# A change to a kernel

A Trainium2 kernel in raw Bass. Each change is traced through the code before it is run; then its result is given, and at the end why.

## The inputs

From the reference program:

~~~python
D_MODEL = 1024
BATCH = 1
SEQ = 512
DEPTH = 1
DEC_BATCH = 8
DEC_SEQ = 4
PAST_LEN = 1024
PAGE_SIZE = 128
NSA_HEADS = 16
NSA_GROUPS = 4
NSA_HPG = NSA_HEADS // NSA_GROUPS
NSA_DK = D_MODEL // NSA_HEADS
CMP_BLOCK = 32
CMP_STRIDE = 16
CMP_HID = 4 * NSA_DK
SEL_BLOCK = 64
N_SEL = 16
WINDOW = 512
FORCE_BONUS = 1e4
N_KV_SLOTS = 4
DIFF_HEADS = 8
DIFF_DD = D_MODEL // (2 * DIFF_HEADS)
DIFF_DV = 2 * DIFF_DD
D_FF = 4 * D_MODEL
NUM_BUCKETS = 32
MAX_DISTANCE = 128
Q_BLOCK = 128
EPS = 1e-6
NEG_INF = -1e30
TINY = 1e-30
SPLIT_SIZES = (NSA_HEADS * NSA_DK, 6 * NSA_GROUPS * NSA_DK, 3 * NSA_HEADS,
               2 * DIFF_HEADS * DIFF_DD, 2 * DIFF_HEADS * DIFF_DD, DIFF_HEADS * DIFF_DV,
               D_MODEL, D_MODEL)
SPLIT_POINTS = tuple(int(v) for v in np.cumsum(SPLIT_SIZES)[:-1])
N_IN = int(sum(SPLIT_SIZES))
kernel_name = "nsa_diffattn_gated_hybrid_step"
~~~

The reference program's inputs, by name, type and shape:

~~~text
x_prompt: float32 [1, 512, 1024]
x_sample: float32 [8, 4, 1024]
cache_nsa_kv: float32 [1, 80, 128, 4, 4, 64]
cache_diff_kv: float32 [1, 80, 128, 2, 8, 128]
cache_nsa_win: float32 [1, 8, 512, 2, 4, 64]
page_table: int32 [8, 8]
rel_bias_table: float32 [32, 24]
attn_norm: float32 [1, 1024]
w_in: float32 [1, 1024, 7728]
nsa_q_gain: float32 [1, 64]
nsa_k_gain: float32 [1, 64]
cmp_pe_k: float32 [1, 32, 64]
cmp_w1_k: float32 [1, 2048, 256]
cmp_w2_k: float32 [1, 256, 64]
cmp_pe_v: float32 [1, 32, 64]
cmp_w1_v: float32 [1, 2048, 256]
cmp_w2_v: float32 [1, 256, 64]
diff_q_gain: float32 [1, 64]
diff_k_gain: float32 [1, 64]
lambda_q1: float32 [1, 64]
lambda_k1: float32 [1, 64]
lambda_q2: float32 [1, 64]
lambda_k2: float32 [1, 64]
diff_subln: float32 [1, 128]
w_o: float32 [1, 1024, 1024]
mlp_norm: float32 [1, 1024]
w_up: float32 [1, 1024, 4096]
w_down: float32 [1, 4096, 1024]
~~~

## The kernel

This version passes the check below. Parts that the changes do not touch are left out, as marked.

~~~python
import math
from contextlib import ExitStack
import numpy as np
import concourse.bass as bass
from concourse import mybir
from concourse.alu_op_type import AluOpType as ALU
F32 = mybir.dt.float32
F32R = mybir.dt.float32r
I32 = mybir.dt.int32
ACT = mybir.ActivationFunctionType
AX = mybir.AxisListType
P = 128
D_MODEL = 1024
SEQ = 512
DEC_B, DEC_T = 8, 4
N_DEC = DEC_B * DEC_T
TOKENS = SEQ + N_DEC
PAST = 1024
PAGE = 128
N_PAGES = PAST // PAGE
HEADS, GROUPS, DK = 16, 4, 64
HPG = HEADS // GROUPS
KVW = GROUPS * DK
CMP_BLOCK, CMP_STRIDE, CMP_HID = 32, 16, 256
SEL_BLOCK = 64
# ... lines 26 to 35 left out
KT = D_MODEL // P
QT = SEQ // P
TT = QT + 1
CW = 512
# ... lines 40 to 43 left out
class Chain:
    def __init__(self, eng, sem, base=0):
        self.eng, self.sem, self.base, self.n = eng, sem, base, 0
    def __call__(self, ins):
        self.n += 1
        ins.then_inc(self.sem, 1)
        self.eng.wait_ge(self.sem, self.base + self.n)
class Space:
# ... lines 52 to 54 left out
    def sb(self, name, shape, dt=F32):
        return self.ctx.enter_context(self.nc.sbuf_tensor(f"{self.stage}_{name}", shape, dt))
    def ps(self, name, shape):
        return self.ctx.enter_context(self.nc.psum_tensor(f"{self.stage}_{name}", shape, F32))
    def sem(self, name):
        self.sems.append(self.nc.alloc_semaphore(f"{self.stage}_{name}"))
        return self.sems[-1]
# ... lines 62 to 65 left out
    return bass.AP(tensor=ap.tensor, offset=ap.offset, ap=[[0, n]] + [list(x) for x in ap.ap][-1:])
Q_N, KV_N, G_N = 0, 1024, 2560
Q_D, K_D, V_D, GA, GB = 2608, 3632, 4656, 5680, 6704
CHUNKS = (
# ... lines 70 to 77 left out
NC = len(CHUNKS)
def project(nc, d):
    with ExitStack() as ctx:
        s = Space(nc, ctx, "pj")
        x = s.sb("x", [P, TT, D_MODEL])
        xh = s.sb("xh", [P, KT, SEQ], F32R)
        xl = s.sb("xl", [P, KT, SEQ], F32R)
        xf = s.sb("xf", [P, 2, CW])
        xsam = s.sb("xsam", [P, KT, N_DEC])
        ident = s.sb("ident", [P, P])
# ... lines 88 to 97 left out
        sq = s.sb("sq", [P, 2, CW])
        stat = s.sb("stat", [P, 2, 3, 8])
# ... lines 100 to 103 left out
        ps = s.ps("ps", [P, TT, CW])
        pt = s.ps("pt", [P, 2, CW])
        ssum_set = s.sem("ssum_set")
        gains_in, table_in, heads_in = s.sem("gains_in"), s.sem("table_in"), s.sem("heads_in")
        x_in = [s.sem(f"x_in{t}") for t in range(TT)]
        x_sq, x_rstd, x_scaled = s.sem("x_sq"), s.sem("x_rstd"), s.sem("x_scaled")
        x_turned, x_copied, x_hi, x_ready = s.sem("x_turned"), s.sem("x_copied"), s.sem("x_hi"), s.sem("x_ready")
# ... lines 111 to 117 left out
        squared, summed, rooted = s.sem("squared"), s.sem("summed"), s.sem("rooted")
        y_ready = s.sem("y_ready")
        stored = [s.sem(f"stored{k}") for k in range(3)]
        dve_step, act_step = s.sem("dve_step"), s.sem("act_step")
        block = ctx.enter_context(nc.Block())
        rows = lambda t: P if t < QT else N_DEC
        units = [(c, t) for c in range(NC + 1) for t in (QT, *range(QT))]
        def dests(c, t):
            name, at = (CHUNKS[c][2], CHUNKS[c][3]) if c < NC else ("g", 0)
# ... lines 127 to 144 left out
        def _(sp):
# ... lines 146 to 167 left out
            for n, (c, t) in enumerate(units):
                if t == QT and c + 2 < NC:
                    sp.wait_ge(tile_done, TT * c + 1)
                    at = CHUNKS[c + 2][0]
# ... lines 172 to 185 left out
        def _(act):
# ... lines 187 to 213 left out
            for n, (c, t) in enumerate(units):
# ... lines 215 to 227 left out
                if kind == "gate":
                    act.wait_ge(tile_done, n + 1)
                    if n >= 3:
                        act.wait_ge(stored[n % 3], store_level[n - 3])
# ... lines 232 to 236 left out
        def _(dve):
            step = Chain(dve, dve_step)
            for t in range(TT):
                nc.vector.nop().then_inc(bank_free[t], 1)
            nc.vector.nop().then_inc(w_split, 1)
# ... lines 242 to 258 left out
            for k in range(KT):
                if k + 1 < KT:
                    gained(k + 1)
                dve.wait_ge(x_hi, k + 1)
                nc.vector.tensor_tensor(xl[:, k, :], xf[:, k % 2, :], xh[:, k, :].bitcast(F32),
                                        ALU.subtract).then_inc(x_ready, 1)
# ... lines 265 to 269 left out
            for j in range(4):
                dve.wait_ge(bias_mm, j + 1)
                nc.vector.tensor_copy(brow[:, 389 * j:389 * (j + 1)], ps[0:24, j, 0:389]).then_inc(bias_row, 1)
            def split(c):
                dve.wait_ge(w_hi, c + 1 if c >= 2 else 1)
                nc.vector.tensor_tensor(wl[:, c % 2, :, :], w[:, c % 2, :, :], wh[:, c % 2, :, :].bitcast(F32),
                                        ALU.subtract).then_inc(w_split, 1)
            split(1)
            dve.wait_ge(w_hi, 2)
            nc.vector.tensor_tensor(wgl[:], wg[:], wgh[:].bitcast(F32), ALU.subtract).then_inc(gates_split, 1)
# ... lines 280 to 283 left out
            for n, (c, t) in enumerate(units):
# ... lines 285 to 287 left out
                if kind != "gate":
                    dve.wait_ge(tile_done, n + 1)
                    if n >= 3:
                        dve.wait_ge(stored[k], store_level[n - 3])
                if kind in ("query", "key", "key_value"):
# ... lines 293 to 295 left out
                    dve.wait_ge(squared, n_sq + 1)
                    nc.vector.tensor_reduce(stat[0:a, m, 0, 0:g], sq[0:a, m, 0:b].rearrange("p (g e) -> p g e", e=DK),
                                            AX.X, ALU.add).then_inc(summed, 1)
                    dve.wait_ge(summed, 2 * n_sq + 1)
                    nc.vector.tensor_scalar(stat[0:a, m, 0, 0:g], stat[0:a, m, 0, 0:g], 1.0 / DK, EPS,
                                            ALU.mult, ALU.add).then_inc(summed, 1)
                    if kind == "key_value":
                        raw = (slice(0, P), slice(KVW, CW)) if t < QT else (slice(64, P), slice(0, P))
                        nc.vector.tensor_copy(y[raw[0], k, raw[1]], ps[raw[0], t, raw[1]]).then_inc(dve_step, 1)
                        step.n += 1
                    dve.wait_ge(rooted, n_sq + 1)
                    step(nc.vector.reciprocal(stat[0:a, m, 2, 0:g], stat[0:a, m, 1, 0:g]))
                    row = {"q": 0, "qd": 1, "diff": 2, "nsa": 3, "win": 3}[CHUNKS[c][2]]
# ... lines 309 to 316 left out
                elif kind == "plain":
                    nc.vector.tensor_copy(y[:, k, 0:cols], ps[:, t, 0:cols]).then_inc(bank_free[t], 1)
# ... lines 319 to 321 left out
        def _(pool):
            pool.wait_ge(first_hi, 1)
            nc.gpsimd.tensor_tensor(wl[:, 0, :, :], w[:, 0, :, :], wh[:, 0, :, :].bitcast(F32), ALU.subtract).then_inc(first_split, 1)
        @block.tensor
        def _(pe):
            pe.wait_ge(table_in, 32)
            pe.wait_ge(mask_row, 1)
            for j in range(4):
                pe.matmul(ps[0:24, j, 0:389], tab[:], hot[:, 389 * j:389 * (j + 1)], start=True, stop=True).then_inc(bias_mm, 1)
            pe.wait_ge(gains_in, 16 * 2)
            pe.wait_ge(x_scaled, TT)
            for k in range(KT):
                if k >= 2:
                    pe.wait_ge(x_copied, k - 1)
                for t in range(QT):
                    ins = pe.transpose(pt[:, k % 2, P * t:P * (t + 1)], x[:, t, P * k:P * (k + 1)], ident[:])
                ins.then_inc(x_turned, 1)
            pe.wait_ge(x_copied, KT)
            for k in range(KT):
                ins = pe.transpose(pt[:, 0, N_DEC * k:N_DEC * (k + 1)], x[0:N_DEC, QT, P * k:P * (k + 1)],
                                   ident[0:N_DEC, 0:N_DEC])
# ... lines 343 to 345 left out
            def chunk(u, c, width, hi, lo, raw):
                pe.wait_ge(bank_free[QT], c + 1)
                for k in range(KT):
                    for j in range(4 if width == CW else 1):
                        n = P if width == CW else width
                        ins = pe.matmul(ps[32 * j:32 * j + 32, QT, 0:n], xsam[:, k, :], raw(k)[:, n * j:n * (j + 1)],
                                        start=k == 0, stop=k == KT - 1)
                ins.then_inc(tile_done, 1)
                for t in range(QT):
                    pe.wait_ge(bank_free[t], c + 1)
                    for k in range(KT):
                        xk = slice(P * t, P * (t + 1))
                        pe.matmul(ps[:, t, 0:width], xh[:, k, xk], hi(k), start=k == 0, stop=False)
                        pe.matmul(ps[:, t, 0:width], xh[:, k, xk], lo(k), start=False, stop=False)
                        ins = pe.matmul(ps[:, t, 0:width], xl[:, k, xk], hi(k), start=False, stop=k == KT - 1)
# ... lines 361 to 364 left out
            with pe.Fori(0, NC // 2) as i:
                for u in range(2):
                    pe.wait_ge(w_split, 2 * i + u + 1)
                    full(u, 2 * i + u)
            pe.wait_ge(w_split, NC)
            full(0, NC - 1)
            pe.wait_ge(gates_split, 1)
            chunk(0, NC, 48, lambda k: wgh[:, k, :], lambda k: wgl[:, k, :], lambda k: wg[:, k, :])
def bucket_of(dist):
    exact = BUCKETS // 2
    if dist < exact:
        return dist
    return min(exact + int(math.log(dist / exact) / math.log(MAX_DIST / exact) * (BUCKETS - exact)), BUCKETS - 1)
def bucket_hot():
    hot = np.zeros((BUCKETS + 1, BROW), np.float32)
    for i in range(BROW):
        dist = BTOP - i
        hot[BUCKETS if dist < 0 else bucket_of(dist), i] = 1.0
    return hot
CH = 64
# ... lines 385 to 636 stand in the diff
def lambda_steps(nc, dve, act_exp_done, lam, lv, step, ready):
    for j in range(2):
        step(nc.vector.tensor_tensor(lv[:, j, :], lv[:, 2 * j, :] if j == 0 else lv[:, 2, :],
                                     lv[:, 1, :] if j == 0 else lv[:, 3, :], ALU.mult))
    nc.vector.tensor_reduce(lam[:, 1:3], lv[:, 0:2, :], AX.X, ALU.add).then_inc(ready, 1)
    dve.wait_ge(act_exp_done, 1)
    step(nc.vector.tensor_tensor(lam[:, 0:1], lam[:, 2:3], lam[:, 1:2], ALU.subtract))
    step(nc.vector.tensor_scalar(lam[:, 0:1], lam[:, 0:1], -LAM_INIT, None, ALU.add))
def prompt_attention(nc, d):
    with ExitStack() as ctx:
        s = Space(nc, ctx, "pa")
        q = s.sb("q", [P, 2, QT, HPG * DK])
        ks = s.sb("ks", [P, 2, QT, 2, DK])
        kw = s.sb("kw", [P, 2, QT, 2, DK])
        kc = s.sb("kc", [CHP, 2, 2, DK])
        vs = s.sb("vs", [P, 2, QT, DK])
        vw = s.sb("vw", [P, 2, QT, DK])
        vc = s.sb("vc", [CHP, 2, DK])
        strip = s.sb("strip", [P, 2, HPG, STRIP])
# ... lines 656 to 663 left out
        kc_t = s.sb("kc_t", [P, CHP])
# ... lines 665 to 675 left out
        ident = s.sb("ident", [P, P])
# ... lines 677 to 679 left out
        ps_s = s.ps("ps_s", [P, 4, CW])
        ps_t = s.ps("ps_t", [P, 2, CW])
        ps_o = s.ps("ps_o", [P, 2, CW])
        consts_in, begun, begun_keys = s.sem("consts_in"), s.sem("begun"), s.sem("begun_keys")
# ... lines 684 to 686 left out
        scores_mm, scored, probs, turned, values_mm = (
            s.sem(n) for n in ("scores_mm", "scored", "probs", "turned", "values_mm"))
        p_copied = [s.sem(f"p_copied{k}") for k in range(2)]
        combined, step_sem, lam_dot, lam_exp = s.sem("combined"), s.sem("dve_step"), s.sem("lam_dot"), s.sem("lam_exp")
# ... lines 691 to 696 left out
        NU, NM = HP * QT * 3, HP * QT
        N_BASE, M_BASE = DHEADS * DU, DHEADS * DM
        G_LOADS, H_LOADS = 12, 4
        class Unit:
            def __init__(self, lhs, rhs, bias, width, values, out, clamp, m, br, nbr):
                self.lhs, self.rhs, self.bias, self.width, self.values, self.out = lhs, rhs, bias, width, values, out
                self.clamp, self.m, self.br, self.nbr = clamp, m, br, nbr
        HALF = [slice(DK * x, DK * (x + 1)) for x in range(2)]
        def group_units(u, m0):
            out = []
            for hp in range(HP):
                for t in range(QT):
# ... lines 709 to 711 left out
                    first = P * (QT - 1 - t)
# ... lines 713 to 730 left out
        def _(sp):
            sp.dma_start(ident[:], d["ident"]).then_inc(consts_in, 16)
            for j, name in enumerate(("lambda_q1", "lambda_k1", "lambda_q2", "lambda_k2")):
                sp.dma_start(lv[:, j, :], spread(d[name], P)).then_inc(consts_in, 16)
            sp.dma_start(gain[:], spread(d["diff_subln"], P)).then_inc(consts_in, 16)
            def tok(ap):
                return ap.rearrange("(t p) c -> p t c", p=P)
            def load_group(g, u):
# ... lines 739 to 747 left out
                for dst, src in pairs:
                    sp.dma_start(dst, src).then_inc(g_in[u], 16)
            def load_head(h, u):
                cols = lambda slot: bass.ds(h * P + slot * 1024, P)
                for dst, src in ((dq[:, u, :, :], tok(d["qd"][0:SEQ, cols(0)])), (dk[:, u, :, :], tok(d["diff_p"][:, cols(0)])),
                                 (dv[:, u, :, :], tok(d["diff_p"][:, cols(1)])),
                                 (dstrip[:, u, :], d["toep"][bass.ds(h + HEADS, 1), :, 0:SEQ].rearrange("h p x -> (h p) x"))):
                    sp.dma_start(dst, src).then_inc(h_in[u], 16)
# ... lines 756 to 774 left out
        def _(pool):
# ... lines 776 to 778 left out
            step = Chain(pool, pool_step)
# ... lines 780 to 788 left out
            nc.gpsimd.nop().then_inc(o_sq, 1)
            pool.wait_ge(window_kept, 16)
        @block.tensor
        def _(pe):
# ... lines 793 to 824 left out
            def turn(x, j, n):
                for a in range(2):
                    pe.wait_ge(probs, 2 * n + a + 1)
                    pe.wait_ge(p_copied[a], n + 1)
                    for k, v in enumerate(x.values):
                        r = v.shape[0]
                        ins = pe.transpose(ps_t[0:r, a, P * k:P * (k + 1)], sc[:, j % 4, a, P * k:P * k + r], ident[:])
                    ins.then_inc(turned, 1)
# ... lines 833 to 842 left out
            def run(units, n0, m0, setup):
                for j in range(len(units) + 3):
                    setup(j)
                    if j < len(units):
                        scores(units[j], j, n0 + j)
                    if 2 <= j < len(units) + 2:
                        turn(units[j - 2], j - 2, n0 + (j - 2))
                    if j >= 3:
                        values(units[j - 3], j - 3, n0 + (j - 3), m0)
# ... lines 852 to 865 left out
        def _(act):
            act.wait_ge(lam_dot, 1)
            nc.scalar.activation(lam[:, 1:3], lam[:, 1:3], ACT.Exp).then_inc(lam_exp, 1)
            def exps(x, j, n):
                for a in range(2):
                    act.wait_ge(scored, 2 * n + a + 5)
                    nc.scalar.activation(sc[:, j % 4, a, 0:x.width], sc[:, j % 4, a, 0:x.width], ACT.Exp, scale=-1.0,
                                         bias=nmax[:, j % 4, a:a + 1], accum_out=rsum[:, x.m % 8, a, x.br:x.br + 1]
# ... lines 874 to 879 left out
            def run(units, n0, setup):
                for j in range(len(units) + 2):
                    setup(j)
                    if j < len(units):
                        exps(units[j], j, n0 + j)
                    if j >= 2:
                        copy(units[j - 2], j - 2, n0 + (j - 2))
# ... lines 887 to 902 left out
        def _(dve):
# ... lines 904 to 910 left out
            step = Chain(dve, step_sem)
# ... lines 912 to 956 left out
            def run(units, n0, setup, scale, combine):
                LAG = 4
                for j in range(len(units) + LAG):
                    setup(j)
                    if j < len(units):
                        score(units[j], j, n0 + j)
                    if 2 <= j < len(units) + 2:
                        copy(units[j - 2], j - 2, n0 + (j - 2))
                    if 3 <= j < len(units) + 3 and units[j - 3].br == units[j - 3].nbr - 1:
                        scale(units[j - 3], n0 + (j - 3))
                    if j >= LAG:
                        x = units[j - LAG]
                        if x.br == x.nbr - 1:
                            combine(x, n0 + (j - LAG))
# ... lines 971 to 993 left out
            step = Chain(dve, step_sem, done)
# ... lines 995 to 1001 left out
ROWS = P // 2
NCOL = PAST + DEC_T
CMPS = ROWS
# ... lines 1005 to 1019 left out
        half, dh = (r // 32) % 2, (r % 32) // DEC_T
# ... lines 1021 to 1029 left out
def decode_attention(nc, d):
    with ExitStack() as ctx:
# ... lines 1032 to 1064 left out
        pg = s.sb("pg", [CMPS, P])
# ... lines 1066 to 1069 left out
        table = s.sb("table", [1, DEC_B * N_PAGES], I32)
        ident = s.sb("ident", [P, P])
# ... lines 1072 to 1079 left out
        consts_in, table_in, b_ready, begun, begun_pe = (
            s.sem(n) for n in ("consts_in", "table_in", "b_ready", "begun", "begun_pe"))
# ... lines 1082 to 1088 left out
        turned, scores_mm, scored = s.sem("turned"), s.sem("scores_mm"), s.sem("scored")
# ... lines 1090 to 1096 left out
        step_sem, lam_dot, lam_exp = s.sem("dve_step"), s.sem("lam_dot"), s.sem("lam_exp")
# ... lines 1098 to 1102 left out
        N = len(STEPS)
        assert N % 3 == 0
        EVEN, ODD = (N + 1) // 2, N // 2
        AT = {x: k for k, x in reversed(list(enumerate(STEPS)))}
# ... lines 1107 to 1113 left out
        TURN_CREDIT = N
# ... lines 1115 to 1135 left out
        def _(sp):
# ... lines 1137 to 1153 left out
            with sp.Fori(0, PAIRS) as i:
                def page(b, k):
# ... lines 1156 to 1183 left out
                def load_k(k):
                    first = N * i + AT["dif", k - 2, 3] + 1 + TURN_CREDIT if k >= 2 else N * i + AT["dif", k + 6, 3] + 1
# ... lines 1186 to 1201 left out
        def _(pool):
            with pool.Fori(0, PAIRS) as i:
# ... lines 1204 to 1210 left out
                for b in range(2):
                    for half in range(2):
                        at = ROWS * b + 32 * half + 16 * half
# ... lines 1214 to 1222 left out
        def _(pe):
# ... lines 1224 to 1226 left out
            def turn(i, j):
# ... lines 1228 to 1277 left out
            def multiply(i, j):
# ... lines 1279 to 1282 left out
                if kind in ("sel", "win", "sel_n", "win_n", "cmp", "dif", "dif_n"):
                    bank, at = score_place(kind, k)
# ... lines 1285 to 1528 left out
def finish(nc, d):
    with ExitStack() as ctx:
# ... lines 1531 to 1545 left out
        ident = s.sb("ident", [P, P])
# ... lines 1547 to 1549 left out
        ps = s.ps("ps", [P, 8, CW])
        h_in, consts_in = s.sem("h_in"), s.sem("consts_in")
# ... lines 1552 to 1554 left out
        merged, turned, t_hi, t_lo = s.sem("merged"), s.sem("turned"), s.sem("t_hi"), s.sem("t_lo")
# ... lines 1556 to 1560 left out
        step_sem, zeroed, y_zeroed, second_part = (s.sem(n) for n in ("dve_step", "zeroed", "y_zeroed", "second_part"))
        block = ctx.enter_context(nc.Block())
        rows = lambda t: P if t < QT else N_DEC
        units = [(t, k) for t in range(TT) for k in range(2)]
        NO = 4
        NU = HALF // 256
# ... lines 1567 to 1579 left out
            def load(n):
                if n >= 2:
                    sp.wait_ge(w_split, n - 1)
                src, k = piece(n)
                sp.dma_start(w[:, n % 2, :].rearrange("p (k c) -> p k c", k=k), src).then_inc(w_in[n % 2], 16)
# ... lines 1585 to 1627 left out
            def high_parts(u):
                t, k = units[u % len(units)]
                act.wait_ge(turned, u + 1)
                nc.scalar.activation(th[:, 4 * k:4 * k + 4, P * t:P * t + rows(t)],
                                     ps[:, 6 + u % 2, 0:4 * rows(t)].rearrange("p (k c) -> p k c", k=4),
                                     ACT.Copy).then_inc(t_hi, 1)
# ... lines 1634 to 1678 left out
            def low_parts(u):
                t, k = units[u % len(units)]
                dve.wait_ge(t_hi, u + 1)
                view = (slice(None), slice(4 * k, 4 * k + 4), slice(P * t, P * t + rows(t)))
                nc.vector.tensor_tensor(tl[view], ps[:, 6 + u % 2, 0:4 * rows(t)].rearrange("p (k c) -> p k c", k=4),
                                        th[view].bitcast(F32), ALU.subtract).then_inc(t_lo, 1)
# ... lines 1685 to 1770 left out
            def turn(u):
                t, k = units[u % len(units)]
                pe.wait_ge(merged, u + 1)
                if u >= 2:
                    pe.wait_ge(t_lo, u - 1)
                n = rows(t)
                src = places[u % 4] if u < len(units) else places[u % 2]
                for j in range(4):
                    ins = pe.transpose(ps[:, 6 + u % 2, n * j:n * (j + 1)], src[0:n, 0, P * j:P * (j + 1)],
                                       ident[0:n, 0:n])
                ins.then_inc(turned, 1)
# ... lines 1782 to 1879 left out
    for source, (name, shape) in VIEWS.items():
# ... lines 1881 to 1884 left out
    for name, shape in SCRATCH.items():
        d[name] = nc.dram_tensor(f"scratch_{name}", shape, F32, kind="Internal").ap()
    for name, shape, _ in OUTPUTS:
# ... lines 1888 to 1891 left out
~~~

## The check

Each version is built for the chip and then run in the instruction-level simulator with its race detector on. The run must end, and the outputs must be finite and agree with the reference within bounds. A version can fail by a data race, a semaphore race, a deadlock, NaN or inf, wrong values, a read of memory that it has not written, or a refusal by the build. The simulator fills memory that was never written with NaN and refuses most reads of bytes that still belong to an earlier tile.

## Change 1, to the kernel above

~~~diff
--- before.py
+++ after.py
@@ -385,252 +385,350 @@
 CHP = SEQ // CMP_STRIDE
 JP = CMP_STRIDE // 2
 CHUNKS_PER_PAGE = PAGE // CMP_STRIDE
-XW = GROUPS * P + 2
+PAGES_AT_ONCE = 2 * N_PAGES
+GW = P + PAGES_AT_ONCE
 def compress(nc, d):
     with ExitStack() as ctx:
         s = Space(nc, ctx, "cm")
         raw = s.sb("raw", [P, 2, CMP_STRIDE, 2 * KVW])
-        laid = s.sb("laid", [P, 2, GROUPS, CMP_STRIDE * DK])
-        xh = s.sb("xh", [P, JP, XW], F32R)
-        xl = s.sb("xl", [P, JP, XW], F32R)
+        xh = s.sb("xh", [P, 2, JP // 2, GROUPS, GW], F32R)
+        xl = s.sb("xl", [P, 2, JP // 2, GROUPS, GW], F32R)
+        laid = s.sb("laid", [P, 2, GROUPS, JP * DK])
         w1h = s.sb("w1h", [P, 2, 2 * JP, CMP_HID], F32R)
         w1l = s.sb("w1l", [P, 2, 2 * JP, CMP_HID], F32R)
         w2 = s.sb("w2", [P, 2, 2, DK])
         pe_t = s.sb("pe_t", [P, 2, 2 * JP])
-        pe_row = s.sb("pe_row", [1, 4 * P])
+        pe_rows = s.sb("pe_rows", [P, 4 * P])
         pe_h = s.sb("pe_h", [P, 4])
+        ones = s.sb("ones", [P, P])
         hid = s.sb("hid", [P, 2, 2, CW])
+        hid_p = s.sb("hid_p", [P, 2, CMP_HID])
         ident = s.sb("ident", [P, P])
         gain = s.sb("gain", [P, DK])
         table = s.sb("table", [1, DEC_B * N_PAGES], I32)
         sq = s.sb("sq", [P, KVW])
         stat = s.sb("stat", [P, 3, GROUPS])
         out = s.sb("out", [P, 2, KVW])
-        pt = s.ps("pt", [P, 4, CW])
-        ph = s.ps("ph", [P, 2, CW])
+        pt = s.ps("pt", [P, 2, CW])
+        ph = s.ps("ph", [P, 4, CW])
         pc = s.ps("pc", [P, 2, CW])
-        consts_in, table_in = s.sem("consts_in"), s.sem("table_in")
+        consts_in, table_in, filled = s.sem("consts_in"), s.sem("table_in"), s.sem("filled")
         w1_in = [s.sem(f"w1_in{k}") for k in range(2)]
-        w1_hi, w1_lo, pe_mm, pe_ready, pads = (s.sem(n) for n in ("w1_hi", "w1_lo", "pe_mm", "pe_ready", "pads"))
+        w1_hi, w1_lo, pe_mm, pe_copied, pe_ready = (s.sem(n) for n in ("w1_hi", "w1_lo", "pe_mm", "pe_copied", "pe_ready"))
+        laid_out = s.sem("laid_out")
         raw_in = [s.sem(f"raw_in{u}") for u in range(2)]
-        laid_out, pe_row_ready = s.sem("laid_out"), s.sem("pe_row_ready")
         turned, x_hi, x_lo = s.sem("turned"), s.sem("x_hi"), s.sem("x_lo")
-        hid_mm, hid_ready, row_mm = s.sem("hid_mm"), s.sem("hid_ready"), s.sem("row_mm")
+        wrapped_hi, wrapped_lo, half_done = s.sem("wrapped_hi"), s.sem("wrapped_lo"), s.sem("half_done")
+        hid_mm, hid_ready, hid_turned, row_mm = s.sem("hid_mm"), s.sem("hid_ready"), s.sem("hid_turned"), s.sem("row_mm")
         squared, summed, rooted, step_sem, out_ready = (
             s.sem(n) for n in ("squared", "summed", "rooted", "dve_step", "out_ready"))
         stored = [s.sem(f"stored{k}") for k in range(2)]
         block = ctx.enter_context(nc.Block())
-        T_UNIT = 2 * GROUPS
-        N_UNITS = DEC_B
+        N_PAIRS = DEC_B // 2
+        N_UNITS = 2 * N_PAIRS
+        HALVES = 2 * N_UNITS
+        BANKS = 4 * HALVES
         w1 = [d[f"cmp_w1_{x}"].rearrange("(k p) n -> p k n", p=P) for x in "kv"]
-        raw_w1 = [laid[:, k, :, :].rearrange("p g c -> p (g c)").rearrange("p (k n) -> p k n", n=CMP_HID) for k in range(2)]
+        raw_w1 = [raw[:, 1, :, :].rearrange("p j e -> p (j e)")[:, 4096 * k:4096 * (k + 1)].rearrange("p (k n) -> p k n", n=CMP_HID)
+                  for k in range(2)]
+        XP = JP * (P + 2)
+        xph, xpl = [[x[:, 0, :, :, :].rearrange("p j g c -> p (j g c)")[:, XP * k:XP * (k + 1)].rearrange("p (j c) -> p j c", j=JP)
+                     for k in range(2)] for x in (xh, xl)]
         nsa_chunks = d["cache_nsa"].rearrange("n (c j) e -> n c j e", j=CMP_STRIDE)
         nsa_p_chunks = d["nsa_p"].rearrange("(c j) e -> c j e", j=CMP_STRIDE)
+        rows_of = lambda n: P if n < N_UNITS else CHP
+        def half_read(v):
+            return (hid_mm, v + 1) if v % 2 else (half_done, v // 2 + 1)
         @block.sync
         def _(sp):
             sp.dma_start(table[:], d["page_table"]).then_inc(table_in, 16)
+            for k in range(2):
+                sp.dma_start(raw_w1[k], w1[k]).then_inc(w1_in[k], 16)
+            with nc.allow_non_contiguous_dma("the position embedding, by contraction row"):
+                for k, x in enumerate("kv"):
+                    sp.dma_start(pe_t[:, k, :], d[f"cmp_pe_{x}"].rearrange("l e -> (l e)").rearrange("(k p) -> p k", p=P)
+                                 ).then_inc(consts_in, 16)
             sp.dma_start(ident[:], d["ident"]).then_inc(consts_in, 16)
+            sp.wait_ge(table_in, 16)
+            def load(pair):
+                for at in range(4):
+                    for i in range(at, PAGES_AT_ONCE, 4):
+                        page = sp.value_load(table[0:1, PAGES_AT_ONCE * pair + i:PAGES_AT_ONCE * pair + i + 1],
+                                             min_val=0, max_val=d["cache_nsa"].shape[0] - 1)
+                        sp.dma_start(raw[i:P:PAGES_AT_ONCE, pair % 2, :, :],
+                                     nsa_chunks[bass.ds(page, 1), :, :, 0:2 * KVW].rearrange("n c j e -> (n c) j e")
+                                     ).then_inc(raw_in[pair % 2], 16)
+            def store(n):
+                sp.wait_ge(out_ready, n + 1)
+                if n < N_UNITS:
+                    i = PAGES_AT_ONCE * (n // 2)
+                    dst = d["kc_s" if n % 2 == 0 else "vc_s"].rearrange("(i c) e -> c i e", c=CHUNKS_PER_PAGE)
+                    for c in range(CHUNKS_PER_PAGE):
+                        sp.dma_start(dst[c, i:i + PAGES_AT_ONCE, :], out[PAGES_AT_ONCE * c:PAGES_AT_ONCE * (c + 1), n % 2, :]
+                                     ).then_inc(stored[n % 2], 16)
+                else:
+                    sp.dma_start(d["kc_p" if n % 2 == 0 else "vc_p"], out[0:CHP, n % 2, :]).then_inc(stored[n % 2], 16)
+            load(0)
             sp.dma_start(gain[:], spread(d["nsa_k_gain"], P)).then_inc(consts_in, 16)
             for k, x in enumerate("kv"):
                 sp.dma_start(w2[:, k, :, :], d[f"cmp_w2_{x}"].rearrange("(h p) n -> p h n", p=P)).then_inc(consts_in, 16)
-                with nc.allow_non_contiguous_dma("the position embedding, by contraction row"):
-                    sp.dma_start(pe_t[:, k, :], d[f"cmp_pe_{x}"].rearrange("l e -> (l e)").rearrange("(k p) -> p k", p=P)
-                                 ).then_inc(consts_in, 16)
+            sp.wait_ge(w1_lo, 2)
+            sp.wait_ge(pe_mm, 1)
+            load(1)
+            for pair in range(2, N_PAIRS):
+                sp.wait_ge(laid_out, 4 * (pair - 1))
+                load(pair)
+                store(2 * pair - 4)
+                store(2 * pair - 3)
+            sp.wait_ge(laid_out, 4 * (N_PAIRS - 1))
+            sp.dma_start(raw[0:CHP, 0, :, :], nsa_p_chunks[:, :, 0:2 * KVW]).then_inc(raw_in[0], 16)
+            for n in range(N_UNITS - 4, N_UNITS + 2):
+                store(n)
             for k in range(2):
-                sp.dma_start(raw_w1[k], w1[k]).then_inc(w1_in[k], 16)
-            sp.wait_ge(table_in, 16)
-            def store(n, k, kn):
-                sp.wait_ge(out_ready, n + 3)
-                sp.dma_start(d["kc_s" if k == 0 else "vc_s"][bass.ds(kn * P, P), :], out[:, k, :]).then_inc(stored[k], 16)
-            def load(pair, u):
-                if pair >= 2:
-                    sp.wait_ge(laid_out, 2 * (pair - 1))
-                for b in range(2):
-                    for pg in range(N_PAGES):
-                        page = sp.value_load(table[0:1, bass.ds((2 * pair + b) * N_PAGES + pg, 1)],
-                                             min_val=0, max_val=d["cache_nsa"].shape[0] - 1)
-                        at = CH * b + CHUNKS_PER_PAGE * pg
-                        sp.dma_start(raw[at:at + CHUNKS_PER_PAGE, u, :, :],
-                                     nsa_chunks[bass.ds(page, 1), :, :, 0:2 * KVW].rearrange("n c j e -> (n c) j e")).then_inc(raw_in[u], 16)
-            load(0, 0)
-            load(1, 1)
-            for pair in range(DEC_B // 2):
-                for k in range(2):
-                    store(2 * pair + k, k, pair)
-                if pair + 2 < DEC_B // 2:
-                    load(pair + 2, pair % 2)
-                elif pair + 2 == DEC_B // 2:
-                    sp.wait_ge(laid_out, 2 * (pair + 1))
-                    sp.dma_start(raw[0:CHP, 0, :, :], nsa_p_chunks[:, :, 0:2 * KVW]).then_inc(raw_in[0], 16)
-            for k, name in enumerate(("kc_p", "vc_p")):
-                sp.wait_ge(out_ready, N_UNITS + k + 3)
-                sp.dma_start(d[name], out[0:CHP, k, :]).then_inc(stored[k], 16)
-            for k in range(2):
-                sp.wait_ge(stored[k], 16 * (DEC_B // 2 + 2))
-        FILL = 16 * 2 * N_PAGES
-        PROMPT = [(N_UNITS + k, 0, k, CHP) for k in range(2)]
-        def loop_units(i):
-            return [(4 * i + 2 * u + k, u, k, P) for u in range(2) for k in range(2)]
+                sp.wait_ge(stored[k], 16 * (CHUNKS_PER_PAGE * N_PAIRS + 1))
+        STORED = lambda n: 16 * CHUNKS_PER_PAGE * (n // 2)
+        RAW_LEVEL = lambda pair: 16 * PAGES_AT_ONCE * (pair // 2 + 1)
         @block.scalar
         def _(act):
             for k in range(2):
                 act.wait_ge(w1_in[k], 16)
                 nc.scalar.activation(w1h[:, k, :, :], raw_w1[k], ACT.Copy).then_inc(w1_hi, 1)
+            def high_parts(v):
+                if v >= 2:
+                    act.wait_ge(*half_read(v - 2))
+                for g in range(GROUPS):
+                    i = 4 * v + g
+                    act.wait_ge(turned, i + 1)
+                    nc.scalar.activation(xh[:, v % 2, :, g, 0:P], pt[:, i % 2, :].rearrange("p (j c) -> p j c", j=4),
+                                         ACT.Copy).then_inc(x_hi, 1)
+                act.wait_ge(x_hi, 4 * v + 4)
+                nc.scalar.activation(xh[:, v % 2, :, :, P:GW], xh[:, v % 2, :, :, 1:1 + PAGES_AT_ONCE].bitcast(F32),
+                                     ACT.Copy).then_inc(wrapped_hi, 1)
+            def gelu(n):
+                if n >= 2:
+                    act.wait_ge(row_mm, n - 1)
+                for ht in range(2):
+                    act.wait_ge(hid_mm, 2 * n + ht + 1)
+                    nc.scalar.activation(hid[:, n % 2, ht, :], ph[:, 2 * (n % 2) + ht, :], ACT.Gelu_apprx_tanh,
+                                         bias=pe_h[:, 2 * (n % 2) + ht:2 * (n % 2) + ht + 1]).then_inc(hid_ready, 1)
+            def norm(n):
+                r = rows_of(n)
+                act.wait_ge(row_mm, n + 1)
+                if n >= 2:
+                    act.wait_ge(summed, n)
+                nc.scalar.activation(sq[0:r, :], pc[0:r, 0, 0:KVW], ACT.Square).then_inc(squared, 1)
+                act.wait_ge(summed, n + 2)
+                nc.scalar.activation(stat[0:r, 1, :], stat[0:r, 0, :], ACT.Sqrt).then_inc(rooted, 1)
             act.wait_ge(pe_ready, 1)
-            act.wait_ge(pads, 2)
-            def high_parts(n, r, jh):
-                for g in range(GROUPS):
-                    m = GROUPS * jh + g
-                    act.wait_ge(turned, T_UNIT * n + m + 1)
-                    if m == 0:
-                        act.wait_ge(hid_mm, 2 * n + 1)
-                    nc.scalar.activation(xh[:, 4 * jh:4 * jh + 4, r * g:r * (g + 1)],
-                                         pt[:, m % 4, 0:4 * r].rearrange("p (j c) -> p j c", j=4), ACT.Copy).then_inc(x_hi, 1)
-            def gelu(n, k, r):
-                for ht in range(2):
-                    act.wait_ge(hid_mm, 2 * n + ht + 2)
-                    nc.scalar.activation(hid[:, k, ht, 0:4 * r], ph[:, ht, 0:4 * r], ACT.Gelu_apprx_tanh,
-                                         bias=pe_h[:, 2 * k + ht:2 * k + ht + 1]).then_inc(hid_ready, 1)
-            def norm(n, kn, r):
-                act.wait_ge(row_mm, n + 1)
-                nc.scalar.activation(sq[0:r, :], pc[0:r, 0, 0:KVW], ACT.Square).then_inc(squared, 1)
-                act.wait_ge(summed, 2 * kn + 2)
-                nc.scalar.activation(stat[0:r, 1, :], stat[0:r, 0, :], ACT.Sqrt).then_inc(rooted, 1)
-            def run(units, key_no):
-                for n, u, k, r in units:
-                    high_parts(n, r, 0)
-                    if k == 1:
-                        norm(n - 1, key_no(u), r)
-                    high_parts(n, r, 1)
-                    gelu(n, k, r)
-            with act.Fori(0, 2) as i:
-                run(loop_units(i), lambda u: 2 * i + u)
-            run(PROMPT, lambda u: DEC_B // 2)
+            for v in range(HALVES):
+                high_parts(v)
+                if v % 2 == 0 and v:
+                    gelu(v // 2 - 1)
+                if v % 4 == 3:
+                    norm((v - 3) // 2)
+            act.wait_ge(*half_read(HALVES - 2))
+            for k in range(2):
+                for jh in range(2):
+                    i = BANKS + 2 * k + jh
+                    act.wait_ge(turned, i + 1)
+                    nc.scalar.activation(xph[k][:, 4 * jh:4 * jh + 4, 0:P], pt[:, i % 2, :].rearrange("p (j c) -> p j c", j=4),
+                                         ACT.Copy).then_inc(x_hi, 1)
+            gelu(N_UNITS - 1)
+            for k in range(2):
+                act.wait_ge(hid_mm, 2 * N_UNITS + k + 1)
+                nc.scalar.activation(hid_p[:, k, :], ph[:, k, 0:CMP_HID], ACT.Gelu_apprx_tanh).then_inc(hid_ready, 1)
+            norm(N_UNITS)
         @block.vector
         def _(dve):
-            nc.vector.nop().then_inc(x_lo, 1)
-            for k in range(2):
-                nc.vector.nop().then_inc(out_ready, 1)
-                nc.vector.nop().then_inc(stored[k], 16)
-            nc.vector.memset(xh[:, :, GROUPS * P:XW].bitcast(F32), 0.0).then_inc(pads, 1)
-            nc.vector.memset(xl[:, :, GROUPS * P:XW].bitcast(F32), 0.0).then_inc(pads, 1)
+            step = Chain(dve, step_sem)
+            nc.vector.memset(pe_rows[:], 0.0).then_inc(filled, 1)
+            nc.vector.memset(ones[:], 1.0).then_inc(filled, 1)
             for k in range(2):
                 dve.wait_ge(w1_hi, k + 1)
                 nc.vector.tensor_tensor(w1l[:, k, :, :], raw_w1[k], w1h[:, k, :, :].bitcast(F32),
                                         ALU.subtract).then_inc(w1_lo, 1)
             dve.wait_ge(pe_mm, 1)
-            nc.vector.tensor_copy(pe_row[:].rearrange("p (k n) -> p k n", k=2), pc[0:1, :, 0:CMP_HID]).then_inc(pe_row_ready, 1)
+            dve.wait_ge(filled, 2)
+            for x in range(4):
+                nc.vector.tensor_copy(pe_rows[32 * x:32 * x + 1, :].rearrange("p (k n) -> p k n", k=2),
+                                      pc[32 * x:32 * x + 1, :, 0:CMP_HID]).then_inc(pe_copied, 1)
             dve.wait_ge(pe_mm, 2)
             nc.vector.tensor_copy(pe_h[:], ph[:, 0, 0:4]).then_inc(pe_ready, 1)
-            dve.wait_ge(w1_lo, 2)
-            def lay_out(n, u, k, r, level):
-                if k == 0:
-                    dve.wait_ge(raw_in[u], level)
-                nc.vector.tensor_copy(laid[0:r, k, :, :].rearrange("p g (j e) -> p g j e", e=DK),
-                                      raw[0:r, u, :, KVW * k:KVW * (k + 1)].rearrange("p j (g e) -> p g j e", e=DK)
+            def lay_out(v):
+                n, jh = divmod(v, 2)
+                pair, k = divmod(n, 2)
+                r, u = rows_of(n), pair % 2
+                if k == 0 and jh == 0:
+                    dve.wait_ge(raw_in[u], RAW_LEVEL(pair) if n < N_UNITS else RAW_LEVEL(N_PAIRS - 2) + 16)
+                if v >= 2:
+                    dve.wait_ge(turned, 4 * (v - 1) if n < N_UNITS else BANKS + v - HALVES - 1 if v > HALVES + 1 else 4 * (v - 1))
+                nc.vector.tensor_copy(laid[0:r, v % 2, :, :].rearrange("p g (j e) -> p g j e", e=DK),
+                                      raw[0:r, u, JP * jh:JP * (jh + 1), KVW * k:KVW * (k + 1)].rearrange("p j (g e) -> p g j e", e=DK)
                                       ).then_inc(laid_out, 1)
-            def low_parts(n, r, jh):
+            lay_out(0)
+            lay_out(1)
+            def low_parts(v):
+                if v >= 2:
+                    dve.wait_ge(*half_read(v - 2))
                 for g in range(GROUPS):
-                    m = GROUPS * jh + g
-                    dve.wait_ge(x_hi, T_UNIT * n + m + 1)
-                    view = (slice(None), slice(4 * jh, 4 * jh + 4), slice(r * g, r * (g + 1)))
-                    nc.vector.tensor_tensor(xl[view], pt[:, m % 4, 0:4 * r].rearrange("p (j c) -> p j c", j=4),
-                                            xh[view].bitcast(F32), ALU.subtract).then_inc(x_lo, 1)
-            def rows(n, k, kn, r, step):
+                    i = 4 * v + g
+                    dve.wait_ge(x_hi, i + 1)
+                    nc.vector.tensor_tensor(xl[:, v % 2, :, g, 0:P], pt[:, i % 2, :].rearrange("p (j c) -> p j c", j=4),
+                                            xh[:, v % 2, :, g, 0:P].bitcast(F32), ALU.subtract).then_inc(x_lo, 1)
+                dve.wait_ge(x_lo, 4 * v + 4)
+                nc.vector.tensor_copy(xl[:, v % 2, :, :, P:GW], xl[:, v % 2, :, :, 1:1 + PAGES_AT_ONCE].bitcast(F32)
+                                      ).then_inc(wrapped_lo, 1)
+            def rows(n):
+                r, k = rows_of(n), n % 2
                 dve.wait_ge(row_mm, n + 1)
-                dve.wait_ge(stored[k], 16 * kn + 16)
-                if k == 1:
+                if n >= 2:
+                    dve.wait_ge(stored[k], STORED(n))
+                if k:
                     nc.vector.tensor_copy(out[0:r, 1, :], pc[0:r, 1, 0:KVW]).then_inc(out_ready, 1)
                     return
-                dve.wait_ge(squared, kn + 1)
+                dve.wait_ge(squared, n // 2 + 1)
                 nc.vector.tensor_reduce(stat[0:r, 0, :], sq[0:r, :].rearrange("p (g e) -> p g e", e=DK),
                                         AX.X, ALU.add).then_inc(summed, 1)
-                dve.wait_ge(summed, 2 * kn + 1)
+                dve.wait_ge(summed, n + 1)
                 nc.vector.tensor_scalar(stat[0:r, 0, :], stat[0:r, 0, :], 1.0 / DK, EPS, ALU.mult, ALU.add).then_inc(summed, 1)
-                dve.wait_ge(rooted, kn + 1)
+                dve.wait_ge(rooted, n // 2 + 1)
                 step(nc.vector.reciprocal(stat[0:r, 2, :], stat[0:r, 1, :]))
                 view = out[0:r, 0, :].rearrange("p (g e) -> p g e", e=DK)
                 step(nc.vector.tensor_tensor(view, pc[0:r, 0, 0:KVW].rearrange("p (g e) -> p g e", e=DK),
                                              stat[0:r, 2, :].unsqueeze(2).to_broadcast([r, GROUPS, DK]), ALU.mult))
                 nc.vector.tensor_tensor(view, view, gain[0:r, :].unsqueeze(1).to_broadcast([r, GROUPS, DK]),
                                         ALU.mult).then_inc(out_ready, 1)
-            def run(units, key_no, step, level):
-                for j, (n, u, k, r) in enumerate(units):
-                    lay_out(n, u, k, r, level)
-                    low_parts(n, r, 0)
-                    if j:
-                        rows(n - 1, 1 - k, kn, r, step)
-                    kn = key_no(u)
-                    low_parts(n, r, 1)
-                rows(n, k, kn, r, step)
             dve.wait_ge(consts_in, 16 * 6)
-            with dve.Fori(0, 2) as i:
-                run(loop_units(i), lambda u: 2 * i + u, Chain(dve, step_sem, 4 * i), FILL * i + FILL)
-            run(PROMPT, lambda u: DEC_B // 2, Chain(dve, step_sem, 8), 2 * FILL + 16)
+            for v in range(HALVES):
+                low_parts(v)
+                if v % 2 == 1 and v >= 3:
+                    rows((v - 3) // 2)
+                lay_out(v + 2)
+            dve.wait_ge(*half_read(HALVES - 2))
+            for k in range(2):
+                for jh in range(2):
+                    i = BANKS + 2 * k + jh
+                    view = (slice(None), slice(4 * jh, 4 * jh + 4), slice(0, P))
+                    dve.wait_ge(x_hi, i + 1)
+                    nc.vector.tensor_tensor(xpl[k][view], pt[:, i % 2, :].rearrange("p (j c) -> p j c", j=4),
+                                            xph[k][view].bitcast(F32), ALU.subtract).then_inc(x_lo, 1)
+                    if k == 0:
+                        lay_out(HALVES + 2 + jh)
+            rows(N_UNITS - 1)
+            for k in range(2):
+                i = BANKS + 4 + k
+                dve.wait_ge(turned, i + 1)
+                dve.wait_ge(row_mm, N_UNITS - 1 + k)
+                nc.vector.tensor_copy(hid[:, k, :, 0:P], pt[:, i % 2, 0:CMP_HID].rearrange("p (h c) -> p h c", h=2)
+                                      ).then_inc(hid_turned, 1)
+            rows(N_UNITS)
+            rows(N_UNITS + 1)
         @block.tensor
         def _(pe):
-            pe.nop().then_inc(hid_mm, 1)
-            pe.wait_ge(consts_in, 16 * 6)
+            pe.wait_ge(consts_in, 16 * 3)
             for k in range(2):
                 pe.wait_ge(w1_in[k], 16)
-                for kt in range(2 * JP):
-                    ins = pe.matmul(pc[0:1, k, 0:CMP_HID], pe_t[:, k, kt:kt + 1], raw_w1[k][:, kt, :],
-                                    start=kt == 0, stop=kt == 2 * JP - 1)
+                for y in range(JP // 2):
+                    for x in range(4):
+                        kt = 4 * y + x
+                        ins = pe.matmul(pc[32 * x:32 * x + 1, k, 0:CMP_HID], pe_t[:, k, kt:kt + 1], raw_w1[k][:, kt, :],
+                                        start=y == 0, stop=y == JP // 2 - 1)
             ins.then_inc(pe_mm, 1)
-            pe.wait_ge(pe_row_ready, 1)
+            pe.wait_ge(pe_copied, 4)
             for x in range(4):
-                ins = pe.matmul(ph[:, 0, x:x + 1], pe_row[0:1, P * x:P * (x + 1)], ident[0:1, 0:1], start=True, stop=True)
+                ins = pe.matmul(ph[:, 0, x:x + 1], pe_rows[:, P * x:P * (x + 1)], ones[:, 0:1], start=True, stop=True)
             ins.then_inc(pe_mm, 1)
-            pe.wait_ge(pe_ready, 1)
-            pe.wait_ge(w1_lo, 2)
-            def turn(n, u, k, r, jh):
-                for g in range(GROUPS):
-                    m = GROUPS * jh + g
-                    if jh:
-                        pe.wait_ge(x_lo, T_UNIT * n + m - 4 + 2)
-                    for j in range(4):
-                        jp = 4 * jh + j
-                        ins = pe.transpose(pt[:, m % 4, r * j:r * (j + 1)],
-                                           laid[0:r, k, g, P * jp:P * (jp + 1)],
-                                           ident[0:r, 0:r])
-                    ins.then_inc(turned, 1)
-            def hidden(n, k, r):
-                for ht in range(2):
-                    col = slice(P * ht, P * (ht + 1))
-                    for jp in range(JP):
-                        if ht == 0 and jp % 4 == 0:
-                            pe.wait_ge(x_lo, T_UNIT * n + GROUPS * (jp // 4 + 1) + 1)
-                        for half in range(2):
-                            mh, ml = xh[:, jp, half:half + 4 * r], xl[:, jp, half:half + 4 * r]
-                            kt = JP * half + jp
-                            o = ph[:, ht, 0:4 * r]
-                            pe.matmul(o, w1h[:, k, kt, col], mh, start=jp == 0 and half == 0, stop=False)
-                            pe.matmul(o, w1h[:, k, kt, col], ml, start=False, stop=False)
-                            ins = pe.matmul(o, w1l[:, k, kt, col], mh, start=False, stop=jp == JP - 1 and half == 1)
-                    ins.then_inc(hid_mm, 1)
-            def second(n, k, r):
-                pe.wait_ge(hid_ready, 2 * n + 2)
-                pe.wait_ge(out_ready, n + 1)
+            def turn(v, g):
+                if g == 0:
+                    pe.wait_ge(laid_out, v + 1)
+                i = 4 * v + g
+                if i >= 2:
+                    pe.wait_ge(x_lo, i - 1)
+                for j in range(4):
+                    ins = pe.transpose(pt[:, i % 2, P * j:P * (j + 1)], laid[:, v % 2, g, P * j:P * (j + 1)], ident[:])
+                ins.then_inc(turned, 1)
+            def turn_prompt(k, jh):
+                pe.wait_ge(laid_out, HALVES + 2 * k + jh + 1)
+                i = BANKS + 2 * k + jh
+                pe.wait_ge(x_lo, i - 1)
+                for j in range(4):
+                    for g in range(GROUPS):
+                        at = P * j + CHP * g
+                        ins = pe.transpose(pt[:, i % 2, at:at + CHP], laid[0:CHP, jh, g, P * j:P * (j + 1)],
+                                           ident[0:CHP, 0:CHP])
+                ins.then_inc(turned, 1)
+            def second(n):
+                r, k = rows_of(n), n % 2
+                if n < N_UNITS:
+                    pe.wait_ge(hid_ready, 2 * n + 2)
+                else:
+                    pe.wait_ge(hid_turned, k + 1)
+                if n >= 2:
+                    pe.wait_ge(out_ready, n - 1)
                 for g in range(GROUPS):
                     for ht in range(2):
                         ins = pe.matmul(pc[0:r, k, DK * g:DK * (g + 1)], hid[:, k, ht, r * g:r * (g + 1)], w2[:, k, ht, :],
                                         start=ht == 0, stop=ht == 1)
                 ins.then_inc(row_mm, 1)
-            def run(units):
-                for j, (n, u, k, r) in enumerate(units):
-                    if j == 0:
-                        pe.wait_ge(x_lo, T_UNIT * n + 1)
-                    pe.wait_ge(laid_out, n + 1)
-                    turn(n, u, k, r, 0)
-                    if j:
-                        second(*prev)
-                    turn(n, u, k, r, 1)
-                    hidden(n, k, r)
-                    prev = (n, k, r)
-                second(*prev)
-            with pe.Fori(0, 2) as i:
-                run(loop_units(i))
-            run(PROMPT)
+            for g in range(GROUPS):
+                turn(0, g)
+            pe.wait_ge(w1_lo, 2)
+            pe.wait_ge(pe_ready, 1)
+            pe.wait_ge(consts_in, 16 * 6)
+            for v in range(HALVES):
+                n, jh = divmod(v, 2)
+                k = n % 2
+                pe.wait_ge(wrapped_hi, v + 1)
+                pe.wait_ge(wrapped_lo, v + 1)
+                if jh == 0 and n >= 2:
+                    pe.wait_ge(hid_ready, 2 * (n - 1))
+                for j in range(4):
+                    jp = 4 * jh + j
+                    for ht in range(2):
+                        col = slice(P * ht, P * (ht + 1))
+                        o = ph[:, 2 * (n % 2) + ht, :].rearrange("p (g c) -> p g c", g=GROUPS)
+                        for half in range(2):
+                            at = slice(PAGES_AT_ONCE * half, PAGES_AT_ONCE * half + P)
+                            mh, ml = xh[:, v % 2, j, :, at], xl[:, v % 2, j, :, at]
+                            kt = JP * half + jp
+                            first, last = jp == 0 and half == 0, jp == JP - 1 and half == 1
+                            pe.matmul(o, w1h[:, k, kt, col], mh, start=first, stop=False)
+                            pe.matmul(o, w1h[:, k, kt, col], ml, start=False, stop=False)
+                            ins = pe.matmul(o, w1l[:, k, kt, col], mh, start=False, stop=last)
+                        if jp == JP - 1:
+                            ins.then_inc(hid_mm, 1)
+                    if jp == JP // 2 - 1:
+                        ins.then_inc(half_done, 1)
+                    if v + 1 < HALVES:
+                        turn(v + 1, j)
+                    else:
+                        turn_prompt(j // 2, j % 2)
+                    if jh == 0 and n >= 1 and j == 1:
+                        second(n - 1)
+            def hidden_prompt(k):
+                pe.wait_ge(x_lo, BANKS + 2 * k + 2)
+                o = ph[:, k, 0:CMP_HID]
+                pe.matmul(o, ones[:], pe_rows[:, CMP_HID * k:CMP_HID * (k + 1)], start=True, stop=False)
+                for jp in range(JP):
+                    for half in range(2):
+                        kt = JP * half + jp
+                        ch, cl = xph[k][:, jp, half:half + P], xpl[k][:, jp, half:half + P]
+                        pe.matmul(o, ch, w1h[:, k, kt, :], start=False, stop=False)
+                        pe.matmul(o, ch, w1l[:, k, kt, :], start=False, stop=False)
+                        ins = pe.matmul(o, cl, w1h[:, k, kt, :], start=False, stop=jp == JP - 1 and half == 1)
+                ins.then_inc(hid_mm, 1)
+            pe.wait_ge(hid_ready, 2 * (N_UNITS - 1))
+            hidden_prompt(0)
+            second(N_UNITS - 1)
+            hidden_prompt(1)
+            for k in range(2):
+                pe.wait_ge(hid_ready, 2 * N_UNITS + k + 1)
+                i = BANKS + 4 + k
+                for ht in range(2):
+                    ins = pe.transpose(pt[:, i % 2, P * ht:P * (ht + 1)], hid_p[:, k, P * ht:P * (ht + 1)], ident[:])
+                ins.then_inc(turned, 1)
+            for k in range(2):
+                second(N_UNITS + k)
 CHP = SEQ // CMP_STRIDE
 HEADS_AT_ONCE = 4
 LAM_INIT = 0.8 - 0.6 * math.exp(-0.3 * 0)
~~~

### Trace

1. Hunk by hunk.
- Constants: `XW` goes; `PAGES_AT_ONCE` = 16 and `GW` = 144 appear.
- SBUF: `xh`/`xl` become [P,2,4,4,144], `laid` halves, and `pe_rows`, `ones`, `hid_p` are new.
- PSUM: `pt` 2 banks, `ph` 4, `pc` 2.
- Semaphores: `filled`, `pe_copied`, `wrapped_hi/lo`, `half_done`, `hid_turned` are new; `pads` and `pe_row_ready` go.
- Views: `raw_w1` moves to `raw[:,1]`; `xph`/`xpl` overlay slot 0 of `xh`/`xl`.
- SP: constants are split around `load(0)`, pages are interleaved by partition, stores use 8 DMAs.
- ACT, DVE, PE: loops are unrolled over 16 halves, plus a prompt tail.

2. Space. Bytes per partition: raw 65536, xh+xl 36864, laid 16384, w1h+w1l 65536, hid 8192, pe_rows, hid_p and out 6144, the small ones about 3800. The total is near 202400 against about 208 KiB. PSUM is 2+4+2 = 8 banks. Both fit.

3. Is the page layout consistent? `raw[i:P:PAGES_AT_ONCE]` puts chunk c of page i at partition 16c+i. The next chunk is column +16, and from chunk 7 it is chunk 0 of page i+1, column i+1. Column 128+i copies column 1+i by `xh[..., P:GW]` from `1:1+PAGES_AT_ONCE`, so that matches. The store uses `"(i c) e -> c i e"` with partitions 16c..16c+15, which inverts it. The last chunk of a batch took a foreign neighbour in the old layout as well.

4. Reuse of `raw[:,1]`. 2×4096 floats fill its 8192. `load(1)` follows `w1_lo` 2 (DVE, which itself waited on ACT's `w1_hi`) and `pe_mm` 1. Every reader is covered.

5. Position rows. Four one-row outputs at partitions 0, 32, 64, 96 share a bank but lie in different quadrants, and the Trainium skill's PSUM page says such groups are independent. DVE waits `pe_mm` 1 and `filled` 2, copies four rows, and PE waits `pe_copied` 4. The other rows of `pe_rows` are zero from the memset, so the product with `ones` sums four partials. `ph` is read under `pe_ready`, which PE awaits before reusing it.

6. Main loop, first trips. `turn(0,0..1)` need only `laid_out` 1; i=2 needs `x_lo` 1, from DVE after `x_hi` 1. `low_parts(0)` follows `consts_in` 96, whose DMAs SP issues without waiting for PE. At v=0 PE waits `wrapped_hi/lo` 1, multiplies, and issues `turn(1,j)` with `laid_out` 2, already emitted. At v=2 slot 0 is rewritten after `half_done` 1. At v=3 it is slot 1 after `hid_mm` 2. No cycle.

7. Middle. `second(0)` stands at v=2, j=1, needing `hid_ready` 2 from `gelu(0)`, which ACT runs after `high_parts(2)`, whose turns PE issued at v=1. `rows(0)` and `norm(0)` come at v=3: `squared` 1, `summed` 1 and 2, `rooted` 1. For n=2 at v=7: `summed` 3, 4, `rooted` 2. `sq` is rewritten after `summed` 2. `second(n)` waits `out_ready` n-1, so `pc` is free; `ph` for unit n waits `hid_ready` 2(n-1). All counts agree.

8. Loads and stores. `load(2)` waits `laid_out` 4 and `load(3)` 8; the prompt load waits 12, with `raw_in[0]` reaching 512+16, the level asked. `stored[k]` gains 128 per unit: `rows(4)` asks 256 after stores 0 and 2; the end asks 16*(32+1) = 528. No next store can be in flight before its `rows(n)`, so these counts are clean.

9. Prompt tail. `BANKS` = 64. ACT and DVE enter slot 0 after `half_done` 8 (v=14). `lay_out(18)` waits `turned` 65 and `lay_out(19)` 66, while PE's `turn_prompt(1,0)` waits `laid_out` 19 and `x_lo` 65; DVE supplies both in that order. The overlay uses 2×1040 of 2304 floats.

10. Is column 128 of `xph` read unwritten? `half:half + P` reaches it, and only v=14 data lie there. They are written and finite, and touch only row 127, which is chunk 31 of group 3. Chunk 31 of the other groups already took a foreign neighbour. No NaN arises.

11. End of the tail. `hidden_prompt(0)` reuses `ph` banks 0 and 1 after `hid_ready` 14. `hid_p` gives 17 and 18; transposes i=68, 69 follow `x_lo` 68; the copy into `hid` waits `turned` 69+k and `row_mm` 7+k. `second(8)` waits `hid_turned` 1 and `out_ready` 7. Closed.

12. Now the split constants. SP issues two `pe_t` loads and `ident` on `consts_in` (48), waits only `table_in` 16, issues `load(0)`, then `gain` and two `w2` loads on the same `consts_in`. PE opens with `pe.wait_ge(consts_in, 16 * 3)` and then reads `pe_t`. Does anything hold the last three back until the first three have landed? `sp.wait_ge(table_in, 16)` covers only the table, and the `value_load`s read only the table. Nothing waits for `consts_in` on SP.

13. So up to six DMAs are in flight on one semaphore while a wait asks for three. The Trainium skill's DMA page states that completion is not FIFO per issuing engine, and that two DMAs in flight sharing a semaphore can pass a wait before the earlier one has landed. The `pe_t` loads are element-wise, 4 bytes per descriptor, so they are the slow ones; `gain` or `w2` increments can fill the 48. The old wait was `16 * 6`, the full total, which had no such ambiguity. The later waits for 96 are still total.

14. Are other partial waits of this kind present? `w1_in[k]` is one DMA each, `table_in` one, and `raw_in[u]` is refilled only after its `laid_out` wait. Only `consts_in` 48 is exposed.

15. Weighing. The arithmetic, banks, space and progress all close. The one open fault is the wait for 48 on `consts_in`, which increments of `gain` and `w2` can meet in place of those of `pe_t` and `ident`. The forecast is a semaphore race; the remaining doubt is whether the detector counts DMAs issued behind sixteen page loads on one queue as able to overtake.

Verdict before the run: it fails with a semaphore race (chance of passing: 30 in 100).

### Result

The version failed with a semaphore race.

~~~text
SemaphoreRace: SP (I-2178) increments semaphore 100:cm_consts_in from 48 to 64 and is not ordered after PE (I-3518)'s wait for it >= 48, which can be met by SP (I-1950) (incremented it to 16), SP (I-1951) (incremented it to 32), SP (I-1952) (incremented it to 48) and also by SP (I-1951) (incremented it to 32), SP (I-1952) (incremented it to 48) and this update: on hardware the wait may pass after either.
~~~

## Trying a fix

Steps 12 and 13 found this. SP (I-1950), (I-1951) and (I-1952) fit the two `pe_t` loads and `ident`; (I-2178) fits `gain`; PE (I-3518) is the wait for 48. A repair must order `gain` and `w2` after those three; an SP wait needs no semaphore.

~~~diff
--- before.py
+++ after.py
@@ -470,4 +470,5 @@
                     sp.dma_start(d["kc_p" if n % 2 == 0 else "vc_p"], out[0:CHP, n % 2, :]).then_inc(stored[n % 2], 16)
             load(0)
+            sp.wait_ge(consts_in, 16 * 3)
             sp.dma_start(gain[:], spread(d["nsa_k_gain"], P)).then_inc(consts_in, 16)
             for k, x in enumerate("kv"):
~~~

Only the first three loads can now bring `consts_in` to 48, since SP issues `gain` and `w2` after that count; their increments follow the ones that PE's wait counted. The total stays 96, no space or semaphore is added, and SP waits only on loads it has already issued, so no cycle arises. The remaining risk is a second fault hidden by the first in the long rewritten pipeline, such as wrong values in the prompt tail. Chance of passing: 84 in 100.

The patched version passed the check.

The run confirms that SP's wait for 48 cures the race in the simulator; the patched version was not run on a chip. PE still starts on the first three loads. Given up is overlap: `gain` and the two `w2` loads now wait for those three to land. `load(1)` and what follows it already stood behind `pe_mm` 1, which PE raises only after its own wait for 48. "A repair must order `gain` and `w2`" is too strong, since a separate semaphore for the early loads would also do.

## Why change 1 failed

The rule comes from the message and the Trainium skill's DMA page: completion is not FIFO per issuing engine, and DMAs in flight that share a semaphore can fill each other's counts. For DMAs in flight on one semaphore, as here, a partial count is safe only if later increments are ordered after the wait or after the increments it counted.

A chip is exposed too: PE could read `pe_t` before it lands and form a wrong bias in `pe_h` (not run). The older kernel waited for `16 * 6`, the full count, before touching `pe_t`.

The trace in hindsight. Steps 12 and 13 decided it, and both hold. That `pe_t` is the slow load in step 13 is a likelihood that no run shows; the race does not need it. The result settles the doubt left in step 15: the checker does count a DMA issued behind sixteen page loads as able to overtake. The patched version leaves the main loop and the prompt tail as they were, so its pass agrees in the simulator with the closures in steps 3 to 11. No second fault was named. Two details in those steps are wrong without changing the outcome: in step 9 DVE gives `x_lo` 65 before `laid_out` 19, not after it, and in step 11 `hidden_prompt(0)` writes only `ph` bank 0, while `hidden_prompt(1)` writes bank 1.

To carry over. Wherever a wait asks for part of a semaphore's DMA total, check that every DMA on that semaphore which the wait does not count is held back until the wait has passed or until the DMAs it counts have landed; otherwise give the early group its own semaphore or wait for the full total.
